# A change to a kernel

A Trainium2 kernel in Tile. Each change is traced through the code before it is run; then its result is given, and at the end why.

## The inputs

From the reference program:

~~~python
D_MODEL = 1024
BATCH = 1
SEQ = 256
DEPTH = 1
CHUNK = 64
D_RNN = 1024
RNN_BLOCKS = 16
RNN_BLOCK_DIM = D_RNN // RNN_BLOCKS
CONV_WIDTH = 4
LRU_C = 8.0
N_HEADS = 16
N_KV_HEADS = 4
HEAD_DIM = 64
D_ATTN = N_HEADS * HEAD_DIM
D_KV = N_KV_HEADS * HEAD_DIM
IDX_HEADS = 8
IDX_DIM = 64
TOPK_MAX = 256
D_FF = 4 * D_MODEL
N_BRANCHES = 2
EPS = 1e-6
SPLITS = (D_RNN, D_RNN, D_ATTN, D_KV, D_KV, IDX_HEADS * IDX_DIM, IDX_DIM, IDX_HEADS, N_BRANCHES * D_MODEL)
D_IN = D_RNN + D_RNN + D_ATTN + D_KV + D_KV + IDX_HEADS * IDX_DIM + IDX_DIM + IDX_HEADS + N_BRANCHES * D_MODEL
ATTN_HEADS = 4
QK_DIM = 64
V_DIM = 2 * QK_DIM
ATTN_WIDTH = ATTN_HEADS * V_DIM
ROPE_DIM = QK_DIM // 4
ROPE_THETA = 500000.0
Q_BLOCK = 128
HYENA_WIDTH = D_MODEL // 2
HYENA_ORDER = 2
FILTER_BANDS = 16
FILTER_EMB = 2 * FILTER_BANDS + 1
FILTER_HIDDEN = 64
DECAY_TARGET = 1e-2
FAST_DECAY_PCT = 0.3
SLOW_DECAY_PCT = 1.5
Q_COLS = ATTN_HEADS * 2 * QK_DIM
K_COLS = ATTN_HEADS * 2 * QK_DIM
def setup_inputs(seed=0):
    out = dict(first_inputs(seed))
    for name, value in second_inputs(seed + 1).items():
        if name != "x":
            out[name + "_2"] = value
    return out
def setup_inputs(seed=0):
    import zlib
    import numpy as np
    out = dict(_drawn_inputs(seed))
    spreads = {}
    factors = {'norm1_w': 2.788,
     'rg_ba': 8.0,
     'rg_bx': 8.0,
     'q_norm_w': 8.0,
     'k_norm_w': 8.0,
     'idx_k_norm_w': 3.891,
     'gate_b': 8.0,
     'norm2_w': 2.713,
     'norm1_g_2': 6.416,
     'short_conv_b_2': 8.0,
     'q_norm_g_2': 35.842,
     'k_norm_g_2': 42.098,
     'lambda_q1_2': 64.0,
     'lambda_k1_2': 32.542,
     'lambda_q2_2': 6.429,
     'lambda_k2_2': 200.0,
     'subln_g_2': 58.568,
     'filt_w1_2': 3.664,
     'filt_b1_2': 8.0,
     'filt_w2_2': 3.409,
     'filt_b2_2': 8.0,
     'filt_w3_2': 3.402,
     'filt_b3_2': 8.0,
     'filt_w_out_2': 3.257,
     'filt_freq_2': 8.0,
     'norm2_g_2': 23.841}
    for name, (base, spread) in spreads.items():
        noise = np.random.default_rng([zlib.crc32(name.encode()), seed]).standard_normal(out[name].shape)
        drawn = base * np.exp(spread * noise) if base else spread * noise
        out[name] = __import__('jax').numpy.asarray(drawn.astype(out[name].dtype))
    for name, factor in factors.items():
        out[name] = (out[name] * factor).astype(out[name].dtype)
    return out
~~~

## The kernel

This version passes the check below.

~~~python
import math
from contextlib import ExitStack
import numpy as np
import concourse.bacc as _bacc
import concourse.bass as bass
import concourse.bass_utils as _bass_utils
import concourse.tile as _tile
from concourse import mybir
F32 = mybir.dt.float32
F32R = mybir.dt.float32r
U32 = mybir.dt.uint32
AF = mybir.ActivationFunctionType
OP = mybir.AluOpType
AX = mybir.AxisListType
P = 128
T = 256
D = 1024
EPS = 1e-6
NEG = -3.0e38
PICKED = -3.4e38
BIG = 1e30
NS = 11
NR = 5
TWO_PI = 2.0 * math.pi
CW1 = 6.28125
CW2 = 0.0019350051879882812
CW3 = TWO_PI - CW1 - CW2
MAGIC = 12582912.0
PI_LO = 3.1415925
GELU_C = math.sqrt(2.0 / math.pi)
def shape_constants():
    f32 = np.float32
    pos = np.arange(T)
    inv = (f32(500000.0) ** (-np.arange(0, 16, 2, dtype=f32) / f32(16))).astype(f32)
    ang = (pos.astype(f32)[:, None] * inv[None, :]).astype(f32)
    cos, sin = np.cos(ang).astype(f32), np.sin(ang).astype(f32)
    small = np.zeros((P, 452), f32)
    small[:, 0:128] = np.eye(P)
    cs = np.concatenate([cos, cos], 1)
    sn = np.concatenate([-sin, sin], 1)
    for t in range(2):
        small[:, 128 + 16 * t:144 + 16 * t] = cs[t * P:(t + 1) * P]
        small[:, 160 + 16 * t:176 + 16 * t] = sn[t * P:(t + 1) * P]
        small[:, 192 + t] = np.arange(P) + t * P
    small[:, 196:452] = np.arange(T)[None, :]
    k = np.arange(256)
    th = 2.0 * np.pi * ((pos[:, None] * k[None, :]) % 512) / 512.0
    fm = np.concatenate([np.cos(th), -np.sin(th)], 1)
    alt = np.where(pos % 2 == 0, 1.0, -1.0)
    fm[:, 256] = alt
    g = np.zeros((512, 256))
    g[0:256] = 2.0 * np.cos(th).T
    g[256:512] = -2.0 * np.sin(th).T
    g[0] = 1.0
    g[256] = alt
    g /= 512.0
    fg = np.zeros((P, 2048), f32)
    fg[:, 0:1024] = fm.reshape(2, P, 512).transpose(1, 0, 2).reshape(P, 1024)
    fg[:, 1024:2048] = g.reshape(4, P, 256).transpose(1, 0, 2).reshape(P, 1024)
    tt = (pos.astype(f32) / f32(255)).astype(f32)
    deltas = np.abs(np.linspace(math.log(1e-2) / 1.5, math.log(1e-2) / 0.3, 512)).astype(f32)
    dec = np.exp(-tt[:, None] * deltas[None, :]).astype(f32)
    dec = dec.reshape(2, P, 512).transpose(1, 0, 2).reshape(P, 1024).copy()
    bands = np.linspace(1e-4, 15, 16).astype(f32)
    a2 = ((f32(2.0 * math.pi / T) * pos.astype(f32))[:, None] * bands[None, :]).astype(f32)
    emb = np.concatenate([tt[:, None], np.cos(a2).astype(f32), -np.sin(a2).astype(f32)], 1)
    delta = np.zeros((16, 16, 32), f32)
    for e in range(16):
        delta[e, e] = 1.0
    return {
        "c_small": small,
        "c_fg": fg,
        "c_decay": dec.astype(f32),
        "c_emb": np.ascontiguousarray(emb.T.astype(f32)),
        "c_delta": delta.reshape(16, 512),
    }
def lay_out(a):
    rows = []
    for nm in ("norm1_w", "conv_w", "conv_b", "rg_ba", "rg_bx", "rg_lambda", "gate_b", "norm2_w", "norm1_g_2",
               "short_conv_w_2", "short_conv_b_2", "hyena_skip_2", "norm2_g_2", "subln_g_2"):
        rows.append(a[nm].reshape(-1, P))
    for nm in ("q_norm_w", "k_norm_w", "idx_k_norm_w", "filt_freq_2", "filt_b1_2", "filt_b2_2", "filt_b3_2"):
        rows.append(np.concatenate([a[nm].reshape(1, 64)] * 2, 1))
    blocks = np.zeros((2, 64, 2, 8, 2, 64), np.float32)
    for g, nm in enumerate(("rg_wa", "rg_wx")):
        w = a[nm].reshape(8, 2, 64, 64)
        for h in range(2):
            blocks[h, :, g, :, h, :] = w[:, h].transpose(1, 0, 2)
    return {
        "vectors": np.ascontiguousarray(np.concatenate(rows, 0).T),
        "rows": np.concatenate([a[nm].reshape(1, 64) for nm in (
            "q_norm_g_2", "k_norm_g_2", "lambda_q1_2", "lambda_k1_2", "lambda_q2_2", "lambda_k2_2")], 0),
        "gate_blocks": blocks.reshape(P, 2048),
    }
_PACKED = ("norm1_w", "conv_w", "conv_b", "rg_ba", "rg_bx", "rg_lambda", "gate_b", "norm2_w", "norm1_g_2",
           "short_conv_w_2", "short_conv_b_2", "hyena_skip_2", "norm2_g_2", "subln_g_2", "q_norm_w", "k_norm_w",
           "idx_k_norm_w", "filt_freq_2", "filt_b1_2", "filt_b2_2", "filt_b3_2", "q_norm_g_2", "k_norm_g_2",
           "lambda_q1_2", "lambda_k1_2", "lambda_q2_2", "lambda_k2_2", "rg_wa", "rg_wx")
def host_arrays(inputs):
    a = {k: np.asarray(v) for k, v in inputs.items()}
    out = {k: v for k, v in a.items() if k not in _PACKED}
    out.update(lay_out(a))
    out.update(shape_constants())
    return out
def build(tc, I, out, dbg=None):
    nc = tc.nc
    ve, ac, te, po, sy = nc.vector, nc.scalar, nc.tensor, nc.gpsimd, nc.sync
    es = ExitStack()
    cst = es.enter_context(tc.tile_pool(name="cst", bufs=1))
    sb = es.enter_context(tc.tile_pool(name="sb", bufs=1))
    psum = es.enter_context(tc.tile_pool(name="ps", bufs=1, space=bass.MemoryType.PSUM))
    dump = dbg if dbg is not None else (lambda *a: None)
    mark = (lambda n: None) if dbg is None else dbg.mark
    def slot(name, dt=F32):
        return sb.tile([P, 2048], dt, name=name, tag="S", bufs=NS)
    def bank(tag="mm"):
        return psum.tile([P, 512], F32, name="bk_" + tag, tag=tag, bufs={"mm": 3, "ac": 5}[tag])
    def col(n, name, bufs=4):
        return sb.tile([P, n], F32, name=name, tag="col%d" % n, bufs=bufs)
    def v3(ap, n):
        return ap.rearrange("p (a b) -> p a b", b=n)
    def bc(ap, axis, n):
        return ap.unsqueeze(axis).to_broadcast([*ap.shape[:axis], n, *ap.shape[axis:]])
    def f(ap):
        return ap.bitcast(F32)
    def mm(o, l, r, start=True, stop=True):
        te.matmul(o, l, r, start=start, stop=stop)
    x_t = slot("x_t")
    xv = x_t.rearrange("p (t d) -> p t d", t=2)
    for t in range(2):
        sy.dma_start(xv[:, t, :], I["x"][0, t * P:(t + 1) * P, :])
    cs = cst.tile([P, 452], F32, name="cs")
    ac.dma_start(cs, I["c_small"])
    idt = cs[:, 0:128]
    vec = cst.tile([P, 176], F32, name="vec")
    ac.dma_start(vec, I["vectors"])
    c1, c2 = vec[:, 0:96], vec[:, 96:176]
    bcr = cst.tile([P, 6, 64], F32, name="bcr")
    po.dma_start(bcr, bass.AP(tensor=I["rows"].tensor, offset=I["rows"].offset, ap=[[0, P], [64, 6], [1, 64]]))
    pieces = []
    def add_fm(key, w, c0, n=2, nk=8):
        for i in range(n):
            pieces.append(((key, i), w[:, c0 + 256 * i:c0 + 256 * (i + 1)].rearrange("(k p) n -> p k n", p=P)))
    def add_tm(key, w, c0, nk=8):
        for h in range(nk // 4):
            pieces.append(((key, h), w[512 * h:512 * (h + 1), c0:c0 + 512].rearrange("(k p) n -> p k n", p=P)))
    w_in, w_in2 = I["w_in"][0], I["w_in_2"][0]
    add_tm("kv", w_in, 3072)
    pieces.append((("ikw", 0), w_in[:, 4096:4168].rearrange("(k p) n -> p k n", p=P)))
    add_fm("iq", w_in, 3584)
    add_tm("q0", w_in, 2048)
    add_tm("q1", w_in, 2560)
    for i in range(4):
        add_fm("rx%d" % i, w_in, 256 * i, 1)
        add_fm("rg%d" % i, w_in, 1024 + 256 * i, 1)
    add_fm("g0", w_in, 4168, 4)
    add_fm("g1", w_in, 5192, 4)
    add_fm("wor", I["w_o_rnn"][0], 0, 4)
    add_fm("woa", I["w_o_attn"][0], 0, 4)
    add_tm("wo0", I["w_out"][0], 0)
    add_tm("wo1", I["w_out"][0], 512)
    wfi, wfo = I["w_ff_in"][0], I["w_ff_out"][0]
    def add_fo(i):
        pieces.append((("fo", i), wfo[256 * i:256 * (i + 1), :].rearrange("(k p) n -> p k n", p=P)))
    for i in range(16):
        pieces.append((("fi", i), wfi[:, 256 * i:256 * (i + 1)].rearrange("(k p) n -> p k n", p=P)))
        if i:
            add_fo(i - 1)
    add_fo(15)
    add_tm("q2", w_in2, 0)
    add_tm("k2", w_in2, 512)
    add_tm("v2", w_in2, 1024)
    add_fm("hz", w_in2, 1536)
    add_fm("h1", w_in2, 2048)
    add_fm("h2", w_in2, 2560)
    add_fm("ga", w_in2, 3072, 4)
    add_fm("gh", w_in2, 4096, 4)
    for key, nm in (("wba", "w_branch_attn_2"), ("wbh", "w_branch_hyena_2")):
        for i in range(2):
            pieces.append(((key, i), I[nm][0][:, 512 * i:512 * (i + 1)].rearrange("(k p) n -> p k n", p=P)))
    add_tm("w20", I["w_out_2"][0], 0)
    add_tm("w21", I["w_out_2"][0], 512)
    for e in range(16):
        for key, nm in (("eg", "w_gate_2"), ("eu", "w_up_2"), ("ed", "w_down_2")):
            for i in range(4):
                pieces.append(((key, e, i), I[nm][0, e, 256 * i:256 * (i + 1), :]
                               .rearrange("(k p) n -> p k n", p=P)))
    index = {k: i for i, (k, _) in enumerate(pieces)}
    first_expert = index["eg", 0, 0]
    n_s = NS - 3
    ring = ["S"] * (n_s - 1) + ["R"] * NR + ["S"]
    cycle = ["wh", "wl", "wh", "wl"] + ["S"] * n_s + ["R"] * NR
    while len(ring) < len(pieces) - first_expert:
        ring += cycle
    loaded = {}
    state = {"next": 0}
    def preload(last):
        while state["next"] <= min(last, len(pieces) - 1):
            i = state["next"]
            k, src = pieces[i]
            tag = "R" if i < first_expert else ring[i - first_expert]
            t = sb.tile([P, 2048], F32, name="w_%d" % i, tag=tag, bufs={"S": NS, "R": NR, "wh": 2, "wl": 2}[tag])
            n = src.shape[1] * src.shape[2]
            tv = t[:, 0:n].rearrange("p (k n) -> p k n", n=src.shape[2])
            sy.dma_start(tv, src)
            loaded[k] = tv
            state["next"] += 1
    def piece(key):
        i = index[key]
        preload(min(i + NR - 1, first_expert - 1) if i < first_expert else i + len(cycle) - 1)
        return loaded.pop(key)
    def split(key):
        raw = piece(key)
        k, n = raw.shape[1], raw.shape[2]
        th = sb.tile([P, 2048], F32R, name="wh", tag="wh", bufs=2)
        tl = sb.tile([P, 2048], F32R, name="wl", tag="wl", bufs=2)
        h = th[:, 0:k * n].rearrange("p (k n) -> p k n", n=n)
        l = tl[:, 0:k * n].rearrange("p (k n) -> p k n", n=n)
        with tc.high_priority():
            ac.copy(h, raw)
            ve.tensor_tensor(l, raw, f(h), OP.subtract)
        return h, l
    def fm(key, x, ps=None, nblk=2):
        h, l = split(key)
        xh, xl = x
        nk = h.shape[1]
        res = []
        for b0 in range(0, h.shape[2] // P, 2):
            ps = bank()
            for b in range(2):
                o = ps[:, b * T:(b + 1) * T]
                cc = slice((b0 + b) * P, (b0 + b + 1) * P)
                for k in range(nk):
                    mm(o, h[:, k, cc], xh[:, k, :], k == 0, False)
                    mm(o, h[:, k, cc], xl[:, k, :], False, False)
                    mm(o, l[:, k, cc], xh[:, k, :], False, k == nk - 1)
            res.append(ps)
        return res
    def tm(key, x, tag="mm"):
        xh, xl = x
        pst = [bank(tag), bank(tag)]
        for half in range(2):
            h, l = split((key, half))
            for k in range(4):
                kk = 4 * half + k
                for t in range(2):
                    ts = slice(t * P, (t + 1) * P)
                    mm(pst[t], xh[:, kk, ts], h[:, k, :], kk == 0, False)
                    mm(pst[t], xh[:, kk, ts], l[:, k, :], False, False)
                    mm(pst[t], xl[:, kk, ts], h[:, k, :], False, kk == 7)
        return pst
    def pair(name):
        th, tl = slot(name + "h", F32R), slot(name + "l", F32R)
        return v3(th, T), v3(tl, T)
    zero = cst.tile([P, 1], F32, name="zero")
    ve.memset(zero, 0.0)
    mhalf = cst.tile([P, 8], F32, name="mhalf")
    ve.memset(mhalf, -0.5)
    ebase = cst.tile([P, 8], F32, name="ebase")
    ve.memset(ebase, math.e)
    def rsqrt_mean(ss, n, cnt):
        ms = col(n, "ms")
        ve.tensor_scalar(ms, ss, 1.0 / cnt, EPS, OP.mult, OP.add)
        rs = col(n, "rs")
        po.tensor_tensor(rs, ms, mhalf[:, 0:n], OP.pow)
        return rs
    def norm_t(xt, w, name):
        xs = slot(name + "s")
        xsv = xs.rearrange("p (t d) -> p t d", t=2)
        ss = col(2, "ss")
        for t in range(2):
            ac.activation(xsv[:, t, :], xt[:, t, :], AF.Square, accum_out=ss[:, t:t + 1])
        rs = rsqrt_mean(ss, 2, D)
        ac.activation(xsv[:, 0, :], xt[:, 0, :], AF.Copy, scale=rs[:, 0:1])
        ve.tensor_scalar(xsv[:, 1, :], xt[:, 1, :], rs[:, 1:2], None, OP.mult)
        h, l = pair(name)
        for j in range(4):
            ps = bank("ac")
            for b in range(2):
                for t in range(2):
                    k = 2 * j + b
                    te.transpose(ps[:, b * T + t * P:b * T + (t + 1) * P], xsv[:, t, k * P:(k + 1) * P], idt)
            for b in range(2):
                k = 2 * j + b
                pb = ps[:, b * T:(b + 1) * T]
                ac.activation(h[:, k, :], pb, AF.Copy, scale=w[:, k:k + 1])
                ve.scalar_tensor_tensor(l[:, k, :], pb, w[:, k:k + 1], f(h[:, k, :]), OP.mult, OP.subtract)
        return h, l
    mark("norm1")
    u = norm_t(xv, c1[:, 0:8], "u")
    mark("kv+idx proj")
    ph1 = ExitStack()
    p1 = ph1.enter_context(tc.tile_pool(name="p1", bufs=1))
    def a2(name):
        return p1.tile([P, 512], F32, name=name, tag="a2", bufs=6)
    def rt(name, dt=F32):
        return p1.tile([P, 512], dt, name=name, tag="r2", bufs=12)
    wab = slot("wab")
    wabv = wab.rearrange("p (g k n) -> p g k n", g=2, k=8)
    po.dma_start(wab, I["gate_blocks"])
    negqk = cst.tile([P, 1], F32, name="negqk")
    ve.tensor_tensor(negqk, c2[:, 73:74], c2[:, 74:75], OP.mult)
    ve.tensor_scalar(negqk, negqk, -0.125, None, OP.mult)
    kvt = slot("kvt")
    kdup = kvt[:, 0:1024].rearrange("p (g t) -> p g t", g=4)
    v_tok = kvt[:, 1024:1536].rearrange("p (t d) -> p t d", t=2)
    ikdup = kvt[:, 1536:1792]
    pst = tm("kv", u)
    for t in range(2):
        ts = slice(t * P, (t + 1) * P)
        ac.copy(v_tok[:, t, :], pst[t][:, 256:512])
        kd = a2("kd")
        ac.activation(kd[:, 0:256], pst[t][:, 0:256], AF.Square)
        ss = col(4, "ssk")
        ve.tensor_reduce(ss, v3(kd[:, 0:256], 64), AX.X, OP.add)
        rs = rsqrt_mean(ss, 4, 64)
        kn = a2("kn")
        ve.tensor_tensor(kn.rearrange("p (g r d) -> p g r d", g=4, r=2), bc(v3(pst[t][:, 0:256], 64), 2, 2),
                         bc(bc(rs, 2, 2), 3, 64), OP.mult)
        ps = bank("ac")
        for g in range(4):
            te.transpose(ps[:, g * P:(g + 1) * P], kn[:, g * P:(g + 1) * P], idt)
        ac.activation(kdup[:, :, ts], v3(ps, P), AF.Copy, scale=negqk[:, 0:1])
    h, l = split(("ikw", 0))
    ps = bank()
    iws = cst.tile([P, 2, 8], F32, name="iws")
    for t in range(2):
        ts = slice(t * P, (t + 1) * P)
        for k in range(8):
            o = ps[:, t * 72:(t + 1) * 72]
            mm(o, u[0][:, k, ts], h[:, k, :], k == 0, False)
            mm(o, u[0][:, k, ts], l[:, k, :], False, False)
            mm(o, u[1][:, k, ts], h[:, k, :], False, k == 7)
    ve.tensor_scalar(iws, v3(ps[:, 0:144], 72)[:, :, 64:72], 64 ** -0.5 * 8 ** -0.5, None, OP.mult)
    sq = a2("sqi")
    ac.activation(v3(sq[:, 0:128], 64), v3(ps[:, 0:144], 72)[:, :, 0:64], AF.Square)
    ss = col(2, "ssi")
    ve.tensor_reduce(ss, v3(sq[:, 0:128], 64), AX.X, OP.add)
    rs = rsqrt_mean(ss, 2, 64)
    ikn = a2("ikn")
    iknv = ikn[:, 0:256].rearrange("p (t r d) -> p t r d", t=2, r=2)
    ve.tensor_tensor(iknv, bc(v3(ps[:, 0:144], 72)[:, :, 0:64], 2, 2), bc(bc(rs, 2, 2), 3, 64), OP.mult)
    ps = bank("ac")
    for t in range(2):
        te.transpose(ps[:, t * P:(t + 1) * P], ikn[:, t * P:(t + 1) * P], idt)
    ac.activation(ikdup, ps[:, 0:256], AF.Copy, scale=c2[:, 75:76])
    iqt = slot("iqt")
    iqv = v3(iqt[:, 0:1024], T)
    for i in range(2):
        ps, = fm(("iq", i), u)
        ac.copy(iqt[:, i * 512:(i + 1) * 512], ps)
    mark("idx")
    spans = ((0, 128), (128, 384))
    sc = p1.tile([P, 384], F32, name="sc", tag="sc", bufs=1)
    mb = p1.tile([P, 384], F32, name="mb", tag="mb", bufs=1)
    ve.memset(sc, 0.0)
    for hd in range(8):
        mp = slice((hd % 2) * 64, (hd % 2 + 1) * 64)
        ps = bank("ac")
        for t, (c0, c1_) in enumerate(spans):
            mm(ps[:, c0:c1_], iqv[mp, hd // 2, t * P:(t + 1) * P], ikdup[mp, 0:c1_ - c0])
        rel = a2("rel")
        ac.activation(rel[:, 0:384], ps[:, 0:384], AF.Relu)
        for t, (c0, c1_) in enumerate(spans):
            ve.scalar_tensor_tensor(sc[:, c0:c1_], rel[:, c0:c1_], iws[:, t, hd:hd + 1], sc[:, c0:c1_], OP.mult, OP.add)
    for t, (c0, c1_) in enumerate(spans):
        ve.memset(sc[0:64, c1_ - 64:c1_], NEG)
        for r in range(8):
            m8 = col(8, "m8")
            ve.max(m8, sc[:, c0:c1_])
            ve.match_replace(sc[:, c0:c1_], m8, sc[:, c0:c1_], PICKED)
    ve.tensor_scalar(mb, sc, -3.35e38, BIG, OP.is_gt, OP.mult)
    mark("q")
    qt = slot("qt")
    qv = v3(qt, T)
    for c in range(2):
        pst = tm("q%d" % c, u, ("ac", "mm")[c])
        for t in range(2):
            sq = a2("sqq")
            ac.activation(sq, pst[t], AF.Square)
            ss = col(8, "ssq")
            ve.tensor_reduce(ss, v3(sq, 64), AX.X, OP.add)
            rs = rsqrt_mean(ss, 8, 64)
            qn = a2("qn")
            ve.tensor_tensor(v3(qn, 64), v3(pst[t], 64), bc(rs, 2, 64), OP.mult)
            ps = bank("ac")
            for b in range(4):
                te.transpose(ps[:, b * P:(b + 1) * P], qn[:, b * P:(b + 1) * P], idt)
            ac.copy(qv[:, 4 * c:4 * c + 4, t * P:(t + 1) * P], v3(ps, P))
    mark("attn1")
    ya = pair("ya")
    for hp in range(8):
        g = hp // 2
        pts = []
        for m in range(2):
            mp = slice(m * 64, (m + 1) * 64)
            ps = bank("ac")
            pr = a2("pr")
            mn = col(2, "mn")
            sm = col(2, "sm")
            for t, (c0, c1_) in enumerate(spans):
                mm(ps[:, c0:c1_], qv[mp, hp, t * P:(t + 1) * P], kdup[mp, g, 0:c1_ - c0])
            for t, (c0, c1_) in enumerate(spans):
                pm = pr[:, c0:c1_]
                ve.tensor_tensor_reduce(pm, ps[:, c0:c1_], mb[:, c0:c1_], 1.0, 3.0e38, OP.add, OP.min, mn[:, t:t + 1])
                ac.activation(pm, pm, AF.Exp, scale=-1.0, bias=mn[:, t:t + 1], accum_out=sm[:, t:t + 1])
            ri = col(2, "ri")
            ve.reciprocal(ri, sm)
            for t, (c0, c1_) in enumerate(spans):
                po.tensor_scalar(pr[:, c0:c1_], pr[:, c0:c1_], ri[:, t:t + 1], None, OP.mult)
            ps = bank("ac")
            for j in range(3):
                te.transpose(ps[:, j * P:(j + 1) * P], pr[:, j * P:(j + 1) * P], idt)
            pt = a2("pt")
            ac.copy(pt[:, 0:384], ps[:, 0:384])
            pts.append(pt)
        ps = bank("ac")
        for m in range(2):
            o = ps[m * 64:(m + 1) * 64]
            mm(o[:, 0:256], v_tok[:, 0, g * 64:(g + 1) * 64], pts[m][:, 0:256], True, False)
            mm(o[:, 128:256], v_tok[:, 1, g * 64:(g + 1) * 64], pts[m][:, 256:384], False, True)
        ac.copy(ya[0][:, hp, :], ps[:, 0:256])
        ve.tensor_tensor(ya[1][:, hp, :], ps[:, 0:256], f(ya[0][:, hp, :]), OP.subtract)
    dump("yaH", f(ya[0]))
    mark("rnn")
    hb = cst.tile([P, 32], F32, name="hb")
    ve.tensor_scalar(hb[:, 0:16], c1[:, 48:64], 0.5, None, OP.mult)
    ve.tensor_scalar(hb[:, 16:32], c1[:, 72:88], 0.5, None, OP.mult)
    lam = c1[:, 64:72]
    sp = cst.tile([P, 8], F32, name="sp")
    la = col(8, "la")
    lz = col(8, "lz")
    ve.tensor_scalar(la, lam, -1.0, None, OP.mult)
    ve.tensor_tensor(lz, la, lam, OP.min)
    po.tensor_tensor(lz, ebase, lz, OP.pow)
    lw = col(8, "lw")
    ve.tensor_scalar(lw, lz, 2.0, None, OP.add)
    ve.reciprocal(lw, lw)
    ve.tensor_tensor(lz, lz, lw, OP.mult)
    ve.tensor_tensor(lw, lz, lz, OP.mult)
    ve.memset(sp, 1.0 / 19.0)
    for j in (17, 15, 13, 11, 9, 7, 5, 3, 1):
        ve.tensor_tensor(sp, sp, lw, OP.mult)
        ve.tensor_scalar(sp, sp, 1.0 / j, None, OP.add)
    ve.tensor_tensor(sp, sp, lz, OP.mult)
    ve.tensor_scalar(sp, sp, 2.0, None, OP.mult)
    ve.tensor_scalar(la, la, 0.0, None, OP.max)
    ve.tensor_tensor(sp, sp, la, OP.add)
    ve.tensor_scalar(sp, sp, 2.0, None, OP.mult)
    sp2 = cst.tile([P, 8], F32, name="sp2")
    ve.tensor_scalar(sp2, sp, -2.0, None, OP.mult)
    yr = pair("yr")
    for i in range(4):
        ps, = fm(("rx%d" % i, 0), u)
        xp = p1.tile([P, 2, 259], F32, name="xp", tag="xp", bufs=2)
        ve.memset(xp[:, :, 0:3], 0.0)
        ac.copy(xp[:, :, 3:259], v3(ps, T))
        xc = rt("xc")
        for b in range(2):
            k = 2 * i + b
            xb = xc[:, b * T:(b + 1) * T]
            ve.tensor_scalar(xb, xp[:, b, 0:T], c1[:, 8 + k:9 + k], c1[:, 40 + k:41 + k], OP.mult, OP.add)
            for j in range(1, 4):
                ve.scalar_tensor_tensor(xb, xp[:, b, j:j + T], c1[:, 8 + 8 * j + k:9 + 8 * j + k], xb, OP.mult, OP.add)
        tr, ti, ea = rt("tr"), rt("ti"), rt("ea")
        for g, to in enumerate((tr, ti)):
            ps = bank()
            for b in range(2):
                k = 2 * i + b
                mm(ps[:, b * T:(b + 1) * T], wabv[:, g, k, :], xc[:, b * T:(b + 1) * T])
            for b in range(2):
                k = 2 * i + b
                ac.activation(to[:, b * T:(b + 1) * T], ps[:, b * T:(b + 1) * T], AF.Tanh, scale=0.5,
                              bias=hb[:, 8 * g + k:8 * g + k + 1])
        for b in range(2):
            k = 2 * i + b
            bs = slice(b * T, (b + 1) * T)
            ac.activation(ea[:, bs], tr[:, bs], AF.Exp, scale=sp2[:, k:k + 1], bias=sp2[:, k:k + 1])
            ac.activation(tr[:, bs], tr[:, bs], AF.Tanh, scale=sp[:, k:k + 1], bias=sp[:, k:k + 1])
        ve.scalar_tensor_tensor(ti, ti, 1.0, xc, OP.add, OP.mult)
        ve.tensor_scalar(ea, ea, 0.5, 0.5, OP.mult, OP.add)
        dd = rt("dd")
        ve.scalar_tensor_tensor(dd, tr, 1.0, ea, OP.add, OP.mult)
        ve.scalar_tensor_tensor(dd, dd, 2.0, ea, OP.subtract, OP.mult)
        ac.activation(tr, tr, AF.Sqrt)
        ve.tensor_tensor(ti, ti, tr, OP.mult)
        ve.tensor_tensor(ti, ti, dd, OP.mult)
        ve.tensor_scalar(dd, dd, -2.0, -1.0, OP.mult, OP.add)
        hh = rt("hh")
        for b in range(2):
            bs = slice(b * T, (b + 1) * T)
            ve.tensor_tensor_scan(hh[:, bs], dd[:, bs], ti[:, bs], 0.0, OP.mult, OP.add)
        ps, = fm(("rg%d" % i, 0), u)
        gl = rt("gl")
        ac.activation(gl, ps, AF.Square)
        ac.activation(gl, gl, AF.Copy, scale=0.044715, bias=1.0)
        ve.tensor_tensor(gl, ps, gl, OP.mult)
        ac.activation(gl, gl, AF.Tanh, scale=GELU_C)
        ve.scalar_tensor_tensor(gl, gl, 1.0, ps, OP.add, OP.mult)
        ve.scalar_tensor_tensor(hh, hh, -0.5, gl, OP.mult, OP.mult)
        dump("yr%d" % i, hh)
        yo = yr[0][:, 2 * i:2 * i + 2, :]
        ac.copy(yo, v3(hh, T))
        ve.tensor_tensor(yr[1][:, 2 * i:2 * i + 2, :], v3(hh, T), f(yo), OP.subtract)
    mark("gates1")
    def gate_tiles(key, bias):
        g = slot(key)
        for i in range(4):
            ps, = fm((key, i), u)
            if bias is None:
                ac.activation(g[:, i * 512:(i + 1) * 512], ps, AF.Tanh, scale=0.5)
            else:
                for b in range(2):
                    k = 2 * i + b
                    ac.activation(g[:, k * T:(k + 1) * T], ps[:, b * T:(b + 1) * T], AF.Tanh, scale=0.5,
                                  bias=bias[:, k:k + 1])
        return g
    def gated_sum(ga, gb, ka, xa, kb, xb, name, tmp):
        m = slot(name + "m")
        mo = pair(name)
        per = 4 if xa[0].shape[1] == 8 else 2
        for i in range(per):
            for j, ps in enumerate(fm((ka, i), xa)):
                c = slice((i * (4 // per) + j) * 512, (i * (4 // per) + j + 1) * 512)
                ve.scalar_tensor_tensor(m[:, c], ga[:, c], 1.0, ps, OP.add, OP.mult)
        for i in range(per):
            for j, ps in enumerate(fm((kb, i), xb)):
                ii = i * (4 // per) + j
                c = slice(ii * 512, (ii + 1) * 512)
                mt = tmp("mt")
                ve.scalar_tensor_tensor(mt, gb[:, c], 1.0, ps, OP.add, OP.mult)
                po.tensor_tensor(mt, mt, m[:, c], OP.add)
                ho = mo[0][:, 2 * ii:2 * ii + 2, :]
                ac.activation(ho, v3(mt, T), AF.Copy, scale=0.5)
                ve.scalar_tensor_tensor(mo[1][:, 2 * ii:2 * ii + 2, :], v3(mt, T), 0.5, f(ho), OP.mult, OP.subtract)
        return mo
    g0 = gate_tiles("g0", hb[:, 16:24])
    g1 = gate_tiles("g1", hb[:, 24:32])
    mo = gated_sum(g0, g1, "wor", yr, "woa", ya, "mo", rt)
    dump("moH", f(mo[0]))
    def project_out(key, x, res, name):
        xo = slot(name)
        xov = xo.rearrange("p (t d) -> p t d", t=2)
        for c in range(2):
            pst = tm("%s%d" % (key, c), x)
            cc = slice(c * 512, (c + 1) * 512)
            for t in range(2):
                ve.tensor_tensor(xov[:, t, cc], pst[t], res[:, t, cc], OP.add)
        return xov
    mark("wout1")
    x_r = slot("x_r")
    xv = x_r.rearrange("p (t d) -> p t d", t=2)
    for t in range(2):
        sy.dma_start(xv[:, t, :], I["x"][0, t * P:(t + 1) * P, :])
    x1 = project_out("wo", mo, xv, "x1")
    dump("x1", x1)
    mark("norm2+ff")
    u = norm_t(x1, c1[:, 88:96], "uf")
    x2t = slot("x2")
    x2 = x2t.rearrange("p (t d) -> p t d", t=2)
    mark("filter")
    fg = slot("fg")
    po.dma_start(fg, I["c_fg"])
    fmat = fg[:, 0:1024].rearrange("p (t s) -> p t s", t=2)
    gmat = fg[:, 1024:2048].rearrange("p (s t) -> p s t", s=4)
    dct = slot("dct")
    po.dma_start(dct[:, 0:1024], I["c_decay"])
    dec = dct[:, 0:1024].rearrange("p (t c) -> p t c", t=2)
    emb = dct[0:33, 1024:1280]
    po.dma_start(emb, I["c_emb"])
    fw = dct[0:64, 1280:1472]
    po.dma_start(fw[0:33, 0:64], I["filt_w1_2"][0])
    po.dma_start(fw[:, 64:128], I["filt_w2_2"][0])
    po.dma_start(fw[:, 128:192], I["filt_w3_2"][0])
    fwo = slot("fwo")
    po.dma_start(fwo[0:64, :], I["filt_w_out_2"][0])
    hid = emb
    for li in range(3):
        kk = 33 if li == 0 else 64
        ps = bank()
        mm(ps[0:64, 0:T], fw[0:kk, li * 64:(li + 1) * 64], hid)
        ar = rt("ar")
        a, q = ar[0:64, 0:T], ar[0:64, T:2 * T]
        ve.tensor_scalar(a, ps[0:64, 0:T], c2[0:64, 77 + li:78 + li], c2[0:64, 76:77], OP.add, OP.mult)
        ve.tensor_scalar(q, a, 1.0 / TWO_PI, MAGIC, OP.mult, OP.add)
        ve.tensor_scalar(q, q, MAGIC, None, OP.subtract)
        for cw in (CW1, CW2, CW3):
            ve.scalar_tensor_tensor(a, q, -cw, a, OP.mult, OP.add)
        ve.tensor_scalar(a, a, PI_LO, -PI_LO, OP.min, OP.max)
        hid = rt("hid")[0:64, 0:T]
        ac.activation(hid, a, AF.Sin)
    dump("hid", hid)
    sds = []
    for n in range(2):
        sd = slot("sd")
        sdv = sd.rearrange("p (s t c) -> p s t c", s=2, t=2)
        sds.append(sdv)
        for t in range(2):
            fs = []
            for dr in range(2):
                ps = bank()
                mm(ps, hid[:, t * P:(t + 1) * P], fwo[0:64, (2 * n + dr) * 512:(2 * n + dr + 1) * 512])
                ft = rt("ft")
                ve.tensor_tensor(ft, ps, dec[:, t, :], OP.mult)
                if dr == 1 and t == 0:
                    ve.memset(ft[0:1, :], 0.0)
                fs.append(ft)
            po.tensor_tensor(sdv[:, 0, t, :], fs[0], fs[1], OP.add)
            po.tensor_tensor(sdv[:, 1, t, :], fs[0], fs[1], OP.subtract)
    mark("ff")
    acc = [[bank("ac") for _ in range(2)] for _ in range(2)]
    def ff_in(i):
        ps, = fm(("fi", i), u)
        r = rt("fr")
        ac.activation(r, ps, AF.Relu)
        ve.scalar_tensor_tensor(r, ps, 0.0, r, OP.max, OP.mult)
        h, l = rt("fh", F32R), rt("fl", F32R)
        ac.copy(h, r)
        po.tensor_tensor(l, r, f(h), OP.subtract)
        return v3(h, T), v3(l, T)
    def ff_out(i, x):
        h, l = split(("fo", i))
        for k in range(2):
            for t in range(2):
                ts = slice(t * P, (t + 1) * P)
                for c in range(2):
                    cc = slice(c * 512, (c + 1) * 512)
                    first, last = i == 0 and k == 0, i == 15 and k == 1
                    mm(acc[t][c], x[0][:, k, ts], h[:, k, cc], first, False)
                    mm(acc[t][c], x[0][:, k, ts], l[:, k, cc], False, False)
                    mm(acc[t][c], x[1][:, k, ts], h[:, k, cc], False, last)
    cur = ff_in(0)
    for i in range(16):
        nxt = ff_in(i + 1) if i < 15 else None
        ff_out(i, cur)
        cur = nxt
    for t in range(2):
        for c in range(2):
            cc = slice(c * 512, (c + 1) * 512)
            ve.tensor_tensor(x2[:, t, cc], acc[t][c], x1[:, t, cc], OP.add)
    dump("x2", x2)
    ph1.close()
    ph2 = ExitStack()
    p1 = ph2.enter_context(tc.tile_pool(name="p2", bufs=1))
    def b2(name, dt=F32):
        return p1.tile([P, 512], dt, name=name, tag="b2", bufs=12)
    mark("norm3")
    u = norm_t(x2, c2[:, 0:8], "u2")
    mark("filterB")
    spa, spb = slot("spa"), slot("spb")
    hy = [None, slot("hy1")]
    spav = spa.rearrange("p (n j c) -> p n j c", n=2, j=2)
    spbv = spb.rearrange("p (n j c) -> p n j c", n=2, j=2)
    spnv = hy[1][:, 1024:2048].rearrange("p (n c) -> p n c", n=2)
    for n in range(2):
        sdv = sds[n]
        for j in range(2):
            for s, dst in ((0, spav), (1, spbv)):
                ps = bank()
                for t in range(2):
                    c0 = s * 256 + j * P
                    mm(ps, fmat[:, t, c0:c0 + P], sdv[:, s, t, :], t == 0, t == 1)
                ac.copy(dst[:, n, j, :], ps)
                if s == 0 and j == 0:
                    ac.copy(spnv[:, n, :], ps)
        ve.memset(spbv[0:1, n, 0, :], 0.0)
        ps = bank()
        for t in range(2):
            mm(ps[0:1, :], fmat[:, t, 256:257], sdv[:, 0, t, :], t == 0, t == 1)
        ac.copy(spnv[0:1, n, :], ps[0:1, :])
    dump("spa", spa)
    mark("qkv2")
    qk = slot("qk")
    qkv = qk.rearrange("p (s h t) -> p s h t", s=2, h=4)
    vz = slot("vz")
    v2 = vz[:, 0:1024].rearrange("p (t d) -> p t d", t=2)
    zt = vz[:, 1024:2048].rearrange("p (t c) -> p t c", t=2)
    ve.tensor_scalar(bcr[:, 0, :], bcr[:, 0, :], 0.125, None, OP.mult)
    for s, key in enumerate(("q2", "k2")):
        pst = tm(key, u, ("mm", "ac")[s])
        for t in range(2):
            sq = b2("sq2")
            ac.activation(sq, pst[t], AF.Square)
            ss = col(8, "ss2")
            ve.tensor_reduce(ss, v3(sq, 64), AX.X, OP.add)
            rs = rsqrt_mean(ss, 8, 64)
            qn = b2("qn2")
            qn3 = v3(qn, 64)
            ve.tensor_tensor(qn3, v3(pst[t], 64), bc(rs, 2, 64), OP.mult)
            po.tensor_tensor(qn3, qn3, bc(bcr[:, s, :], 1, 8), OP.mult)
            ra = p1.tile([P, 2, 8, 16], F32, name="ra", tag="ra", bufs=2)
            cos, sin = cs[:, 128 + 16 * t:144 + 16 * t], cs[:, 160 + 16 * t:176 + 16 * t]
            po.tensor_tensor(ra[:, 0], qn3[:, :, 0:16], bc(cos, 1, 8), OP.mult)
            po.tensor_tensor(ra[:, 1, :, 0:8], qn3[:, :, 8:16], bc(sin[:, 0:8], 1, 8), OP.mult)
            po.tensor_tensor(ra[:, 1, :, 8:16], qn3[:, :, 0:8], bc(sin[:, 8:16], 1, 8), OP.mult)
            po.tensor_tensor(qn3[:, :, 0:16], ra[:, 0], ra[:, 1], OP.add)
            ps = bank("ac")
            for b in range(4):
                te.transpose(ps[:, b * P:(b + 1) * P], qn[:, b * P:(b + 1) * P], idt)
            ac.copy(qkv[:, s, :, t * P:(t + 1) * P], v3(ps, P))
    dump("qk", qk)
    pst = tm("v2", u)
    for t in range(2):
        ac.copy(v2[:, t, :], pst[t])
    lp = p1.tile([P, 2, 64], F32, name="lp", tag="lp", bufs=1)
    ve.tensor_tensor(lp, bcr[:, 2:6:2, :], bcr[:, 3:6:2, :], OP.mult)
    ls = col(2, "ls")
    ve.tensor_reduce(ls, lp, AX.X, OP.add)
    po.tensor_tensor(ls, ebase[:, 0:2], ls, OP.pow)
    lamt = cst.tile([P, 1], F32, name="lamt")
    ve.tensor_tensor(lamt, ls[:, 0:1], ls[:, 1:2], OP.subtract)
    ve.tensor_scalar(lamt, lamt, 0.8 - 0.6 * math.exp(0.0), None, OP.add)
    mark("attn2")
    ot = slot("ot", F32R)
    oh, ol = v3(ot[:, 0:1024], T), v3(ot[:, 1024:2048], T)
    g8 = cst.tile([P, 1], F32, name="g8")
    ve.tensor_scalar(g8, c2[:, 72:73], 0.8, None, OP.mult)
    pso = [bank("ac"), bank("ac")]
    for h in range(4):
        prs, nms, sms = [], [], []
        for m in range(2):
            mp = slice(m * 64, (m + 1) * 64)
            ps = bank("ac")
            for t in range(2):
                mm(ps[:, t * T:(t + 1) * T], qkv[mp, 0, h, t * P:(t + 1) * P], qkv[mp, 1, h, :])
            nm = col(2, "nm")
            ve.tensor_reduce(nm, v3(ps, T), AX.X, OP.max, negate=True)
            pr = b2("pr2")
            sm = col(2, "sm2")
            for t in range(2):
                ms = slice(t * T, (t + 1) * T)
                ac.activation(pr[:, ms], ps[:, ms], AF.Exp, bias=nm[:, t:t + 1], accum_out=sm[:, t:t + 1])
            ve.reciprocal(sm, sm)
            prs.append(pr)
            sms.append(sm)
        ve.tensor_scalar(sms[1], sms[1], lamt[:, 0:1], None, OP.mult)
        pt = bank("ac")
        for t in range(2):
            ms = slice(t * T, (t + 1) * T)
            po.tensor_scalar(prs[1][:, ms], prs[1][:, ms], sms[1][:, t:t + 1], None, OP.mult)
            ve.scalar_tensor_tensor(prs[0][:, ms], prs[0][:, ms], sms[0][:, t:t + 1], prs[1][:, ms], OP.mult,
                                    OP.subtract)
            for kt in range(2):
                te.transpose(pt[:, kt * T + t * P:kt * T + (t + 1) * P],
                             prs[0][:, t * T + kt * P:t * T + (kt + 1) * P], idt)
        at = b2("at")
        ac.copy(at, pt)
        for t in range(2):
            for kt in range(2):
                mm(pso[t][:, h * P:(h + 1) * P], at[:, kt * T + t * P:kt * T + (t + 1) * P],
                   v2[:, kt, h * P:(h + 1) * P], kt == 0, kt == 1)
    for t in range(2):
        sq = b2("sq3")
        ac.activation(sq, pso[t], AF.Square)
        ss = col(4, "ss3")
        ve.tensor_reduce(ss, v3(sq, P), AX.X, OP.add)
        rs = rsqrt_mean(ss, 4, P)
        on = b2("on")
        ve.tensor_tensor(v3(on, P), v3(pso[t], P), bc(rs, 2, P), OP.mult)
        ps = bank("ac")
        for b in range(4):
            te.transpose(ps[:, b * P:(b + 1) * P], on[:, b * P:(b + 1) * P], idt)
        hs = oh[:, :, t * P:(t + 1) * P]
        ac.activation(hs, v3(ps, P), AF.Copy, scale=g8[:, 0:1])
        ve.scalar_tensor_tensor(ol[:, :, t * P:(t + 1) * P], v3(ps, P), g8[:, 0:1], f(hs), OP.mult, OP.subtract)
    dump("oh", f(oh))
    mark("hyproj")
    hy[0] = slot("hy0")
    hyv = [v3(hy[0], T)[:, 0:4], v3(hy[0], T)[:, 4:8], v3(hy[1], T)[:, 0:4]]
    for j, key in enumerate(("hz", "h1", "h2")):
        for i in range(2):
            ps, = fm((key, i), u)
            xp = p1.tile([P, 2, 258], F32, name="xp2", tag="xp", bufs=2)
            ve.memset(xp[:, :, 0:1], 0.0)
            ve.memset(xp[:, :, 257:258], 0.0)
            ac.copy(xp[:, :, 1:257], v3(ps, T))
            for b in range(2):
                k = 4 * j + 2 * i + b
                o = hyv[j][:, 2 * i + b, :]
                ve.tensor_scalar(o, xp[:, b, 0:T], c2[:, 8 + k:9 + k], c2[:, 44 + k:45 + k], OP.mult, OP.add)
                for jj in (1, 2):
                    ve.scalar_tensor_tensor(o, xp[:, b, jj:jj + T], c2[:, 8 + 12 * jj + k:9 + 12 * jj + k], o,
                                            OP.mult, OP.add)
    mark("hyena")
    ht = slot("ht", F32R)
    hh_, hl_ = v3(ht[:, 0:1024], T), v3(ht[:, 1024:2048], T)
    z = hyv[0]
    for n in range(2):
        for t in range(2):
            ps = bank("ac")
            for b in range(4):
                te.transpose(ps[:, b * P:(b + 1) * P], z[:, b, t * P:(t + 1) * P], idt)
            ac.copy(zt[:, t, :], ps)
        yv = [b2("yt") for _ in range(4)]
        for j in range(2):
            pr_, pi_ = bank("ac"), bank("ac")
            for s, ps in ((0, pr_), (1, pi_)):
                for t in range(2):
                    c0 = s * 256 + j * P
                    mm(ps, fmat[:, t, c0:c0 + P], zt[:, t, :], t == 0, t == 1)
            aj = spav[:, n, j, :]
            bj = spbv[:, n, j, :]
            aj2 = spnv[:, n, :] if j == 0 else aj
            t1, t2 = b2("t1"), b2("t2")
            ve.tensor_tensor(t1, pr_, aj, OP.mult)
            ve.tensor_tensor(t2, pi_, bj, OP.mult)
            po.tensor_tensor(yv[j], t1, t2, OP.subtract)
            t1, t2 = b2("t3"), b2("t4")
            ve.tensor_tensor(t1, pr_, bj, OP.mult)
            ve.tensor_tensor(t2, pi_, aj2, OP.mult)
            po.tensor_tensor(yv[2 + j], t1, t2, OP.add)
        for i in range(2):
            ps = bank("ac")
            for b in range(2):
                for s in range(4):
                    mm(ps[:, b * T:(b + 1) * T], yv[s][:, (2 * i + b) * P:(2 * i + b + 1) * P], gmat[:, s, :], s == 0,
                       s == 3)
            for b in range(2):
                k = 2 * i + b
                zb = z[:, k, :]
                ve.scalar_tensor_tensor(zb, zb, c2[:, 56 + 4 * n + k:57 + 4 * n + k], ps[:, b * T:(b + 1) * T], OP.mult,
                                        OP.add)
            zz = z[:, 2 * i:2 * i + 2, :]
            ve.tensor_tensor(zz, zz, hyv[1 + n][:, 2 * i:2 * i + 2, :], OP.mult)
            if n == 1:
                ho = hh_[:, 2 * i:2 * i + 2, :]
                ac.copy(ho, zz)
                po.tensor_tensor(hl_[:, 2 * i:2 * i + 2, :], zz, f(ho), OP.subtract)
    dump("z", z)
    mark("gates2")
    ga = gate_tiles("ga", None)
    gh = gate_tiles("gh", None)
    mo = gated_sum(ga, gh, "wba", (oh, ol), "wbh", (hh_, hl_), "mo2", b2)
    mark("wout2")
    preload(first_expert - 1)
    preload(first_expert + n_s + NR - 2)
    x3 = project_out("w2", mo, x2, "x3")
    dump("x3", x3)
    mark("router")
    wr = p1.tile([P, 8, 16], F32, name="wr", tag="wr", bufs=1)
    po.dma_start(wr, I["w_router_2"][0].rearrange("(k p) e -> p k e", p=P))
    po.tensor_tensor(wr, wr, bc(c2[:, 64:72], 2, 16), OP.mult)
    dlt = b2("dlt")[0:16].rearrange("e (f s) -> e f s", f=16)
    po.dma_start(dlt, I["c_delta"].rearrange("e (f s) -> e f s", f=16))
    xs = sb.tile([P, 2048], F32, name="xs", tag="wh", bufs=2)
    xsv = xs.rearrange("p (t d) -> p t d", t=2)
    ss = col(2, "ssr")
    for t in range(2):
        ac.activation(xsv[:, t, :], x3[:, t, :], AF.Square, accum_out=ss[:, t:t + 1])
    rs = rsqrt_mean(ss, 2, D)
    xt = sb.tile([P, 2048], F32, name="xt", tag="wl", bufs=2)
    xtv = v3(xt, T)
    for j in range(4):
        ps = bank("ac")
        for b in range(2):
            for t in range(2):
                k = 2 * j + b
                te.transpose(ps[:, b * T + t * P:b * T + (t + 1) * P], x3[:, t, k * P:(k + 1) * P], idt)
        if j % 2:
            ve.tensor_copy(xt[:, j * 512:(j + 1) * 512], ps)
        else:
            ac.copy(xt[:, j * 512:(j + 1) * 512], ps)
    ps = bank()
    for k in range(8):
        mm(ps[0:16, 0:T], wr[:, k, :], xtv[:, k, :], k == 0, k == 7)
    lt = b2("lt")[0:16, 0:T]
    ve.tensor_copy(lt, ps[0:16, 0:T])
    ps = bank()
    for t in range(2):
        te.transpose(ps[:, t * 16:(t + 1) * 16], lt[:, t * P:(t + 1) * P], idt[0:16, 0:16])
    lg = p1.tile([P, 2, 16], F32, name="lg", tag="lg", bufs=1)
    ve.tensor_tensor(lg, v3(ps[:, 0:32], 16), bc(rs, 2, 16), OP.mult)
    dump("lg", lg)
    nm = col(2, "nmr")
    ve.tensor_reduce(nm, lg, AX.X, OP.max, negate=True)
    sm = col(2, "smr")
    for t in range(2):
        ac.activation(lg[:, t, :], lg[:, t, :], AF.Exp, bias=nm[:, t:t + 1], accum_out=sm[:, t:t + 1])
    ve.reciprocal(sm, sm)
    ve.tensor_tensor(lg, lg, bc(sm, 2, 16), OP.mult)
    ps = bank()
    for t in range(2):
        te.transpose(ps[0:16, t * P:(t + 1) * P], lg[:, t, :], idt)
    af = b2("af")[0:16, 0:T]
    ve.tensor_copy(af, ps[0:16, 0:T])
    gv = p1.tile([16, 32], F32, name="gv", tag="gv", bufs=1)
    gi = p1.tile([16, 32], U32, name="gi", tag="gi", bufs=1)
    for r in range(4):
        s8 = slice(8 * r, 8 * r + 8)
        ve.max(gv[:, s8], af)
        ve.max_index(gi[:, s8], gv[:, s8], af)
        if r < 3:
            ve.match_replace(af, gv[:, s8], af, -1.0)
    gf = p1.tile([16, 32], F32, name="gf", tag="gf", bufs=1)
    ve.tensor_copy(gf, gi)
    dump("gf", gf)
    gx = [b2("gx0")[0:16], b2("gx1")[0:16]]
    for j, src in enumerate((gf, gv)):
        ve.tensor_tensor(gx[j].rearrange("e (f s) -> e f s", f=16), dlt, bc(src, 1, 16), OP.mult)
    one16 = p1.tile([16, P], F32, name="one16", tag="one16", bufs=1)
    ve.memset(one16, 1.0)
    ps = bank()
    mm(ps, one16, gx[0])
    ohv = [b2("oh0", F32R), b2("oh1", F32R)]
    for t in range(2):
        ve.tensor_scalar(ohv[t], ps, cs[:, 192 + t:193 + t], None, OP.is_equal)
    ps = bank()
    for j in range(2):
        for g in range(4):
            mm(ps[:, 4 * j + g:4 * j + g + 1], gx[j][:, g * P:(g + 1) * P], one16[:, 0:1])
    gc = p1.tile([P, 8], F32, name="gc", tag="gc", bufs=1)
    ve.tensor_copy(gc, ps[:, 0:8])
    oht = p1.tile([P, 4, T], F32, name="oht", tag="oht", bufs=1)
    for g in range(4):
        po.tensor_scalar(oht[:, g, :], cs[:, 196:452], gc[:, g:g + 1], gc[:, 4 + g:5 + g], OP.is_equal, OP.mult)
    xh, xl = sb.tile([P, 2048], F32R, name="xhr", tag="wh", bufs=2), sb.tile([P, 2048], F32R, name="xlr", tag="wl", bufs=2)
    xhv, xlv = xh.rearrange("p (t d) -> p t d", t=2), xl.rearrange("p (t d) -> p t d", t=2)
    for t in range(2):
        ac.activation(xsv[:, t, :], x3[:, t, :], AF.Copy, scale=rs[:, t:t + 1])
        ac.copy(xhv[:, t, :], xsv[:, t, :])
        po.tensor_tensor(xlv[:, t, :], xsv[:, t, :], f(xhv[:, t, :]), OP.subtract)
    xin = [slot("xin0"), slot("xin1")]
    for k in range(8):
        ps = bank()
        for t in range(2):
            mm(ps, xhv[:, t, k * P:(k + 1) * P], ohv[t], t == 0, False)
            mm(ps, xlv[:, t, k * P:(k + 1) * P], ohv[t], False, t == 1)
        dst = xin[k // 4][:, (k % 4) * 512:(k % 4 + 1) * 512]
        if k % 2:
            ve.tensor_scalar(dst, ps, c2[:, 64 + k:65 + k], None, OP.mult)
        else:
            ac.activation(dst, ps, AF.Copy, scale=c2[:, 64 + k:65 + k])
    mark("experts")
    acc = [[bank("ac") for _ in range(2)] for _ in range(2)]
    eo = None
    for e in range(16):
        gu = []
        for key in ("eg", "eu"):
            ps = bank()
            for i in range(4):
                w = piece((key, e, i))
                for k in range(2):
                    kk = 2 * i + k
                    xs_ = xin[kk // 4][:, (kk % 4) * 512 + e * 32:(kk % 4) * 512 + (e + 1) * 32]
                    for j in range(4):
                        te.matmul(ps[32 * j:32 * j + 32, 0:T], xs_, w[:, k, j * T:(j + 1) * T], start=kk == 0,
                                  stop=kk == 7, skip_group_check=True)
            gu.append(ps)
        hs = b2("hs")
        ac.activation(hs[:, 0:T], gu[0][:, 0:T], AF.Silu)
        ve.tensor_tensor(hs[:, 0:T], gu[1][:, 0:T], hs[:, 0:T], OP.mult)
        ps = bank("ac")
        for m in range(2):
            te.transpose(ps[:, m * P:(m + 1) * P], hs[:, m * P:(m + 1) * P], idt)
        hT = b2("hT")
        ac.copy(hT[:, 0:T], ps[:, 0:T])
        ps = bank()
        for i in range(4):
            w = piece(("ed", e, i))
            for k in range(2):
                kk = 2 * i + k
                xs_ = hT[:, (kk % 2) * P + (kk // 2) * 32:(kk % 2) * P + (kk // 2) * 32 + 32]
                for j in range(4):
                    te.matmul(ps[32 * j:32 * j + 32, 0:T], xs_, w[:, k, j * T:(j + 1) * T], start=kk == 0,
                              stop=kk == 7, skip_group_check=True)
        q = e % 4
        if q == 0:
            eo = [b2("eo0"), b2("eo1")]
        for j in range(4):
            eng = ve.tensor_copy if j % 2 else ac.copy
            eng(eo[j // 2][32 * q:32 * q + 32, (j % 2) * T:(j % 2 + 1) * T], ps[32 * j:32 * j + 32, 0:T])
        if q == 3:
            g = e // 4
            for t in range(2):
                for c in range(2):
                    mm(acc[t][c], oht[:, g, t * P:(t + 1) * P], eo[c], g == 0, g == 3)
    for t in range(2):
        for c in range(2):
            o = b2("oo")
            ve.tensor_tensor(o, acc[t][c], x3[:, t, c * 512:(c + 1) * 512], OP.add)
            sy.dma_start(out[0, t * P:(t + 1) * P, c * 512:(c + 1) * 512], o)
    ph2.close()
    es.close()
def kernel(**inputs):
    arrays = host_arrays(inputs)
    nc = _bacc.Bacc("TRN2", target_bir_lowering=False, num_devices=1)
    aps = {k: nc.dram_tensor("in_%s_dram" % k, a.shape, mybir.dt.from_np(a.dtype), kind="ExternalInput").ap()
           for k, a in arrays.items()}
    out = nc.dram_tensor("out_0_dram", (1, T, D), F32, kind="ExternalOutput").ap()
    with _tile.TileContext(nc) as tc:
        build(tc, aps, out)
    nc.finalize()
    r = _bass_utils.run_bass_kernel_spmd(nc, [{"in_%s_dram" % k: a for k, a in arrays.items()}], core_ids=[0])
    return r.results[0]["out_0_dram"]
~~~

## The check

Each version is built for the chip and then run in the instruction-level simulator with its race detector on. The run must end, and the outputs must be finite and agree with the reference within bounds. A version can fail by a data race, a semaphore race, a deadlock, NaN or inf, wrong values, a read of memory that it has not written, or a refusal by the build. The simulator fills memory that was never written with NaN and refuses most reads of bytes that still belong to an earlier tile. Tile gives a tile its slot at its first write; tiles of one tag take their slots in the order in which the code first writes them, while other ready work may be reordered; a deadlock over slots is found when the kernel is built. The race detector takes semaphore waits and drains, with what follows from them, as order. Queue order serves between TensorE's matmuls and transposes, except in the row-tile case below; on another engine it does not order a compute instruction's write after an earlier compute instruction's read, whatever the distance. It also counts as data races, when nothing orders them, two engines on one PSUM bank and 32-partition quadrant, reads included; two matmuls from different row tiles of one tiling mode into one bank and quadrant; and two Pool instructions in which different Q7 cores both read or both write the same 16 partitions, the cores being counted from each operand's start partition. A wait on an engine's compute instruction covers its earlier compute instructions. Most reads of SBUF or PSUM bytes last written under another tensor's name are refused, padding included.

## Change 1, to the kernel above

~~~diff
--- before.py
+++ after.py
@@ -114,8 +114,8 @@
     def slot(name, dt=F32):
         return sb.tile([P, 2048], dt, name=name, tag="S", bufs=NS)
     def bank(tag="mm"):
-        return psum.tile([P, 512], F32, name="bk_" + tag, tag=tag, bufs={"mm": 3, "ac": 5}[tag])
-    def col(n, name, bufs=4):
+        return psum.tile([P, 512], F32, name="bk_" + tag, tag=tag, bufs={"mm": 3, "ac": 4, "rn": 1}[tag])
+    def col(n, name, bufs=16):
         return sb.tile([P, n], F32, name=name, tag="col%d" % n, bufs=bufs)
     def v3(ap, n):
         return ap.rearrange("p (a b) -> p a b", b=n)
@@ -294,7 +294,7 @@
     def a2(name):
         return p1.tile([P, 512], F32, name=name, tag="a2", bufs=6)
     def rt(name, dt=F32):
-        return p1.tile([P, 512], dt, name=name, tag="r2", bufs=12)
+        return p1.tile([P, 512], dt, name=name, tag="r2", bufs=11)
     wab = slot("wab")
     wabv = wab.rearrange("p (g k n) -> p g k n", g=2, k=8)
     po.dma_start(wab, I["gate_blocks"])
@@ -407,7 +407,7 @@
             ri = col(2, "ri")
             ve.reciprocal(ri, sm)
             for t, (c0, c1_) in enumerate(spans):
-                po.tensor_scalar(pr[:, c0:c1_], pr[:, c0:c1_], ri[:, t:t + 1], None, OP.mult)
+                ve.tensor_scalar(pr[:, c0:c1_], pr[:, c0:c1_], ri[:, t:t + 1], None, OP.mult)
             ps = bank("ac")
             for j in range(3):
                 te.transpose(ps[:, j * P:(j + 1) * P], pr[:, j * P:(j + 1) * P], idt)
@@ -464,7 +464,7 @@
                 ve.scalar_tensor_tensor(xb, xp[:, b, j:j + T], c1[:, 8 + 8 * j + k:9 + 8 * j + k], xb, OP.mult, OP.add)
         tr, ti, ea = rt("tr"), rt("ti"), rt("ea")
         for g, to in enumerate((tr, ti)):
-            ps = bank()
+            ps = bank("rn")
             for b in range(2):
                 k = 2 * i + b
                 mm(ps[:, b * T:(b + 1) * T], wabv[:, g, k, :], xc[:, b * T:(b + 1) * T])
~~~

### Trace

1. The hunks, in order.
- `bank`: PSUM tag "ac" goes from 5 slots to 4, a new tag "rn" gets 1, "mm" stays at 3.
- `col`: default `bufs` goes from 4 to 16 for tags col2, col4, col8 in pool `sb`.
- `rt`: tag "r2" in `p1` goes from 12 slots to 11, each [128, 512].
- attn1: the scaling of `pr` by `ri` moves from GpSimd to VectorE.
- rnn: the gate matmuls `wabv` × `xc` take `bank("rn")` in place of "mm".

2. PSUM space. Each tile is 512 fp32, one 2 KiB bank. 3 + 4 + 1 = 8. The Trainium skill, "PSUM — Partial Sum Buffer", gives 8 banks per partition, so it fits exactly.

3. SBUF space, per partition. Tags grow by 12 slots each; tiles are padded to 32 bytes per partition, so 3 × 12 × 32 = 1152 bytes more. "r2" gives back 2048 bytes in phase 1, a net shrink. Phase 2 in bytes: S 11 × 8192 = 90112; R 40960; wh and wl 32768; col 48 × 32 = 1536; cst about 4600; b2 24576; ra 2048; lp 512; xp 2 × 2080 = 4160; wr 512; lg 128; gv, gi, gf 384; one16 512; gc 32; oht 4096. Sum about 206,900 against about 208 KiB = 212,992 usable. Roughly 6,000 bytes remain.

4. The VectorE scaling. `pr` is SBUF fp32, in place with identical ranges; `ri[:, t:t + 1]` is a pointer scalar written by `ve.reciprocal(ri, sm)` just before. `pr` columns 0:384 were written by the Exp activations. Both dependencies are tile accesses, for which Tile places the waits, and all operands start at partition 0. Legal and written before read.

5. Tag "rn", one slot. Trip i=0, g=0: two matmuls, each start and stop, write columns 0:256 and 256:512; two Tanh activations read them into `tr`. g=1 waits for that release; the activations need only `hb` and the `tr` slot. Trips 1 to 3 repeat this. It serializes without a cycle.

6. Tag "r2", 11 slots. An rnn trip allocates xc, tr, ti, ea, dd, hh, gl: 7, all dead by the trip's end. The filter holds the last `hid` plus two `ft`. `ff_in` holds fr, fh, fl for `cur` and `nxt`: at most 6. Eleven covers each.

7. Tag "ac" with 4 slots: how many tiles must live together at each use?
- `norm_t`, kv, idx: one at a time, each released by its readers.
- q, c=0: `tm("q0", u, "ac")` holds 2, plus a transpose bank: 3.
- attn1: each bank is read out before the next is needed.
- ff: `acc = [[bank("ac") ...` holds 4 through 16 trips. Inside, `fm` uses `bank()`, and the filter uses `bank()`, both "mm". The next "ac" tile is in `norm_t(x2, ...)`, after the adds into `x2` release `acc`. Four suffices.
- qkv2, s=1: 2 plus 1. attn2: `pso` 2, with `ps` m=0, `ps` m=1 and `pt` rotating through the other two; `ps` is released by its Exp, which needs no `pt`.
- hyena: `pr_`, `pi_` per j, released by the four products.

8. The experts. `acc = [[bank("ac") for _ in range(2)] for _ in range(2)]` again names 4 tiles, and every trip also runs `ps = bank("ac")` for the `hs` transposes. Slots come at first write.
- e=0..3: the transpose bank takes a slot; `ac.copy(hT[:, 0:T], ps[:, 0:T])` releases it. `acc` is still unwritten.
- e=3, `q == 3`, g=0: `mm(acc[t][c], oht[:, g, ...], eo[c], g == 0, g == 3)` writes all four tiles. All 4 "ac" slots are held.
- e=4: `te.transpose(ps[:, m * P:(m + 1) * P], hs...)` needs a fifth. Same-tag tiles are first written in code order, so it cannot go ahead of the `acc` writes.

9. Can any `acc` tile be released first? Its last access is `ve.tensor_tensor(o, acc[t][c], x3[...], OP.add)` after the loop, which follows the g=3 matmul at e=15 and the g=1 matmul at e=7. The g=1 matmul reads `eo`, whose rows 0:32 come from the e=4 "ed" matmuls, which read `hT`, copied from the e=4 transpose bank. That bank waits for an `acc` release. With 5 slots the fifth carried this rotation; with 4 the cycle is closed on every schedule.

10. Weighing. Space fits, and the hunks on `col`, "r2", VectorE and "rn" close. The only fault found is the "ac" slot cycle at expert 4, certain and independent of timing. A deadlock over slots is found at build, so the forecast is a deadlock before simulation begins.

Verdict before the run: it deadlocks (chance of passing: 2 in 100).

### Result

The version deadlocked.

~~~text
DeadlockException: Deadlock detected!
Tile bk_ac_7224 (needed by I-7225, InstMatmult from kernel.py::954) is waiting for a slot of tag 'ac' of pool 'ps' (bufs=4); all of that tag's slots are held by bk_ac_6581, bk_ac_6582, bk_ac_6583, bk_ac_6584.
Tile w_170_7240 (needed by I-7241, InstDMACopy from kernel.py::205) is waiting for a slot of tag 'S' of pool 'sb' (bufs=11); all of that tag's slots are held by w_153_7042, w_154_7052, w_155_7062, w_165_7181, w_166_7191, w_167_7201, w_168_7211, w_169_7230, x3_6293, xin0_6531, xin1_6532.
Tile w_173_7277 (needed by I-7278, InstDMACopy from kernel.py::205) is waiting for a slot of tag 'R' of pool 'sb' (bufs=5); all of that tag's slots are held by w_156_7072, w_157_7091, w_158_7101, w_159_7111, w_160_7121.
Tile w_178_7328 (needed by I-7329, InstDMACopy from kernel.py::205) is waiting for a slot of tag 'wh' of pool 'sb' (bufs=2); all of that tag's slots are held by w_161_7140, w_163_7160.
Tile w_179_7338 (needed by I-7339, InstDMACopy from kernel.py::205) is waiting for a slot of tag 'wl' of pool 'sb' (bufs=2); all of that tag's slots are held by w_162_7150, w_164_7170.
If the tiles on a line above must be live at the same time, raise bufs= for their tag or give some of them another tag.
  line 990, in kernel: with _tile.TileContext(nc) as tc:
~~~

## Trying a fix

Steps 8 and 9 found this fault: bk_ac_7224 is the expert-4 transpose bank, and bk_ac_6581 to bk_ac_6584 are the four acc tiles. The S, R, wh and wl lines are weight loads queued behind it. The transposes need a bank outside "ac"; "rn" is idle there.

~~~diff
--- before.py
+++ after.py
@@ -950,5 +950,5 @@
         ac.activation(hs[:, 0:T], gu[0][:, 0:T], AF.Silu)
         ve.tensor_tensor(hs[:, 0:T], gu[1][:, 0:T], hs[:, 0:T], OP.mult)
-        ps = bank("ac")
+        ps = bank("rn")
         for m in range(2):
             te.transpose(ps[:, m * P:(m + 1) * P], hs[:, m * P:(m + 1) * P], idt)
~~~

The transposes take the single "rn" slot, last used by the rnn gates and released each trip by the copy into hT, which waits on no acc tile. The four acc tiles then keep all "ac" slots safely. PSUM stays at 3 + 4 + 1 = 8 banks, and SBUF is unchanged; phase 1 sums to about 211,900 of about 212,800 bytes. A fault hidden behind the build deadlock is the remaining small risk. Chance of passing: 95 in 100.

The patched version passed the check.

The run confirms that the slot cycle is gone and that the build and the simulator's checks pass; the patched version was not run on a chip. The patch cures the fault and keeps every hunk. It gives up the rotation of the `hs` transposes over several "ac" slots before the `acc` writes at e=3; later, the original had one slot left too. Tag "mm" is another place that the code offers. No hunk was tested alone.

## Why change 1 failed

The rule comes from the message and the code: a tag needs as many slots as tiles that must be live together, and a tile holds its slot from its first write to its last access. In the original kernel the fifth "ac" slot carried the transpose bank, released each trip by the copy into `hT`, beside the four accumulators that stay live until the loop ends.

On a chip. The build stops while the instructions are being ordered, so no program exists and nothing reaches a chip.

The trace in hindsight. The forecast was right, and steps 8 and 9 decided it. In step 3 the "cst about 4600" was an estimate, and the roughly 6,000 spare bytes are those of phase 2; phase 1, by the forecast of the try, is tighter. The patched version, with the same SBUF pools, settles that space fits and that four "ac" slots serve every phase in step 7.

To carry over. When a change lowers `bufs` of a tag, in PSUM or in SBUF, count at every use of that tag the tiles that must be live together, above all long-lived accumulators plus any scratch tile of the same tag allocated inside the loop that feeds them.
